# A change to a kernel

A Trainium2 kernel in Tile for eight cores. Each change is traced through the code before it is run; then its result is given, and at the end why.

## The inputs

From the reference program:

~~~python
D_MODEL = 2048
BATCH = 1
SEQ = 512
DEPTH = 1
CHUNK = 64
Q_BLOCK = 128
HEAD_DIM = 64
N_HEADS_DIFF = D_MODEL // (4 * HEAD_DIM)
N_HEADS_SB = D_MODEL // (4 * HEAD_DIM)
N_HEADS_CH = D_MODEL // (4 * HEAD_DIM)
DIFF_WIDTH = N_HEADS_DIFF * 2 * HEAD_DIM
SB_WIDTH = N_HEADS_SB * HEAD_DIM
CH_WIDTH = N_HEADS_CH * HEAD_DIM
MIX_WIDTH = DIFF_WIDTH + SB_WIDTH + CH_WIDTH
QKV_WIDTH = 3 * MIX_WIDTH
LEFT_CHUNKS = 8
BAND = (LEFT_CHUNKS + 1) * CHUNK
MAX_REL = 128
N_REL = (CHUNK - 1) + MAX_REL + 1
D_FF = 5632
CONV_WIDTH = 3
NORM_EPS = 1e-6
SUBLN_EPS = 1e-5
kernel_name = 'hybrid_chunk_causal_diff_sb_band_encoder'
_drawn_inputs = setup_float32
def setup_float32(seed: int = 0) -> dict:
    key = jax.random.key(0)
    ks = jax.random.split(key, 20)
    def nrm(k, shape, scale):
        return jax.random.normal(k, shape, jnp.float32) * scale
    def gain(k, shape):
        return 1.0 + nrm(k, shape, 0.05)
    return {
        'x': nrm(ks[0], (BATCH, SEQ, D_MODEL), 1.0),
        'attn_norm': gain(ks[1], (DEPTH, D_MODEL)),
        'w_qkv': nrm(ks[2], (DEPTH, D_MODEL, QKV_WIDTH), D_MODEL ** -0.5),
        'lambda_q1': nrm(ks[3], (DEPTH, HEAD_DIM), 0.1),
        'lambda_k1': nrm(ks[4], (DEPTH, HEAD_DIM), 0.1),
        'lambda_q2': nrm(ks[5], (DEPTH, HEAD_DIM), 0.1),
        'lambda_k2': nrm(ks[6], (DEPTH, HEAD_DIM), 0.1),
        'diff_subln': gain(ks[7], (DEPTH, 2 * HEAD_DIM)),
        'sb_norm': gain(ks[8], (DEPTH, N_HEADS_SB, HEAD_DIM)),
        'rel_bias': nrm(ks[9], (DEPTH, N_HEADS_CH, N_REL), 0.2),
        'ch_norm': gain(ks[10], (DEPTH, N_HEADS_CH, HEAD_DIM)),
        'w_o': nrm(ks[11], (DEPTH, MIX_WIDTH, D_MODEL), MIX_WIDTH ** -0.5),
        'ffn_norm': gain(ks[12], (DEPTH, D_MODEL)),
        'w_gate': nrm(ks[13], (DEPTH, D_MODEL, D_FF), D_MODEL ** -0.5),
        'w_up': nrm(ks[14], (DEPTH, D_MODEL, D_FF), D_MODEL ** -0.5),
        'conv_w': nrm(ks[15], (DEPTH, CONV_WIDTH, D_FF), CONV_WIDTH ** -0.5),
        'conv_b': nrm(ks[16], (DEPTH, D_FF), 0.02),
        'w_down': nrm(ks[17], (DEPTH, D_FF, D_MODEL), D_FF ** -0.5),
        'final_norm': gain(ks[18], (D_MODEL,)),
    }
def setup_float32(seed=0):
    import zlib
    import numpy as np
    out = dict(_drawn_inputs(seed))
    spreads = {}
    factors = {'lambda_q1': 4.379,
     'lambda_k1': 3.175,
     'lambda_q2': 64.0,
     'sb_norm': 2.939,
     'ch_norm': 2.73,
     'conv_b': 6.856,
     'diff_subln': 4.242,
     'ffn_norm': 3.115}
    for name, (base, spread) in spreads.items():
        noise = np.random.default_rng([zlib.crc32(name.encode()), seed]).standard_normal(out[name].shape)
        drawn = base * np.exp(spread * noise) if base else spread * noise
        out[name] = jnp.asarray(drawn.astype(out[name].dtype))
    for name, factor in factors.items():
        out[name] = (out[name] * factor).astype(out[name].dtype)
    return out
def setup_inputs():
    return {k: jnp.asarray(v).astype(jnp.bfloat16) for k, v in setup_float32(0).items()}
~~~

## The kernel

This version passes the check below.

~~~python
import numpy as np
import concourse.bass as bass
from concourse import mybir
BF = mybir.dt.bfloat16
F32 = mybir.dt.float32
ACT = mybir.ActivationFunctionType
ALU = mybir.AluOpType
AX = mybir.AxisListType
GROUPS = [list(range(8))]
CORES = ("core_a", "core_b", "hbm")
NEG = -30000.0
def input_shard_spec():
    return {
        "w_o": (None, None, CORES),
        "w_gate": (None, None, CORES),
        "w_up": (None, None, CORES),
        "w_down": (None, None, CORES),
        "conv_w": (None, None, CORES),
        "conv_b": (None, CORES),
        "sb_norm": (None, CORES, None),
        "ch_norm": (None, CORES, None),
        "rel_bias": (None, CORES, None),
        "ffn_norm": (None, CORES),
        "final_norm": (CORES,),
    }
def _alibi_table():
    p = np.arange(128)[:, None]
    j = np.arange(512)[None, :]
    dist = np.abs(p - j + 384).astype(np.float32)
    tab = np.stack([-(2.0 ** (-(h + 1))) * dist for h in range(8)]).astype(np.float32)
    mask = (j - 384) // 64 > p // 64
    tab = np.where(mask[None], np.float32(NEG), tab)
    return tab.reshape(8 * 128, 512)
def kernel(tc, ins, outs):
    nc = tc.nc
    PE, DVE, SC, PL, SP = nc.tensor, nc.vector, nc.scalar, nc.gpsimd, nc.sync
    pid = SP.partition_id()
    pid_g = PL.partition_id()
    out = outs[0][0]
    x = ins["x"][0]
    alibi_dram = nc.inline_tensor(_alibi_table(), name="alibi_table")
    relrow_dram = nc.dram_tensor("relrow_scratch", [1, 640], BF)
    SC.preload_act_table_set("natural_log_exp_and_others")
    P = tc.sbuf_pool(name="persist", bufs=1)
    pp = P.__enter__()
    psA_cm = tc.psum_pool(name="ps", bufs=1)
    ps = psA_cm.__enter__()
    def bankA(shape, dt=F32, name="pa"):
        return ps.tile(shape, dt, tag="A", bufs=3, name=name)
    def bankG(shape, dt=F32, name="pg"):
        return ps.tile(shape, dt, tag="G", bufs=4, name=name)
    wo = pp.tile([128, 16, 256], BF, name="wo")
    wgu = pp.tile([128, 16, 1408], BF, name="wgu")
    wd = pp.tile([128, 8, 5, 256], BF, name="wd")
    wd6 = pp.tile([64, 8, 256], BF, name="wd6")
    ygd = [pp.tile([128, 8, 256], BF, name=f"ygd{h}") for h in range(2)]
    ygs = [pp.tile([128, 8, 256], BF, name=f"ygs{h}") for h in range(2)]
    xg = [[pp.tile([128, 8, 256 + 4 * m], BF, name=f"xg{h}_{m}") for m in range(2)] for h in range(2)]
    x1T = pp.tile([128, 2, 512], BF, name="x1T")
    xsend = [[pp.tile([128, 256 + 4 * m], BF, name=f"xsend{h}_{m}") for m in range(2)] for h in range(2)]
    ph1_cm = tc.sbuf_pool(name="ph1", bufs=1)
    p1 = ph1_cm.__enter__()
    w1 = p1.tile([128, 16, 2, 3, 64], BF, name="w1")
    w2 = p1.tile([128, 16, 3, 128], BF, name="w2")
    wd_flat = wd[:].rearrange("p r t d -> p (r t d)")
    x0 = p1.tile([128, 2, 2048], BF, name="x0")
    xs = [x0[:], wd_flat[:, 0:4096].rearrange("p (b d) -> p b d", b=2)]
    hT = [p1.tile([128, 16, 256], BF, name=f"hT{h}") for h in range(2)]
    xcol = p1.tile([128, 4, 256], BF, name="xcol")
    ones_f = pp.tile([128, 128], F32, name="ones_f")
    DVE.memset(ones_f[:], 1.0)
    ident_f = pp.tile([128, 128], F32, name="ident_f")
    PL.affine_select(out=ident_f[:], in_=ones_f[:], pattern=[[-1, 128]], compare_op=ALU.is_equal, fill=0.0, base=0, channel_multiplier=1)
    ident = pp.tile([128, 128], BF, name="ident")
    DVE.tensor_copy(ident[:], ident_f[:])
    anti = pp.tile([128, 128], BF, name="anti")
    PL.affine_select(out=anti[:], in_=ones_f[:], pattern=[[1, 128]], compare_op=ALU.is_equal, fill=0.0, base=-127, channel_multiplier=1)
    anti96 = pp.tile([96, 96], BF, name="anti96")
    PL.affine_select(out=anti96[:], in_=ones_f[0:96, 0:96], pattern=[[1, 96]], compare_op=ALU.is_equal, fill=0.0, base=-95, channel_multiplier=1)
    nones = pp.tile([128, 128], BF, name="nones")
    DVE.memset(nones[:], -1.0)
    negU = pp.tile([128, 128], BF, name="negU")
    PL.affine_select(out=negU[:], in_=nones[:], pattern=[[-1, 128]], compare_op=ALU.is_ge, fill=0.0, base=0, channel_multiplier=1)
    ones_b = pp.tile([128, 128], BF, name="ones_b")
    DVE.memset(ones_b[:], 1.0)
    ones_d = pp.tile([128, 128], BF, name="ones_d")
    DVE.memset(ones_d[:], 1.0 / 128)
    ones_s = pp.tile([128, 128], BF, name="ones_s")
    DVE.memset(ones_s[:], 0.0)
    DVE.memset(ones_s[0:64, 0:64], 1.0 / 64)
    DVE.memset(ones_s[64:128, 64:128], 1.0 / 64)
    onec = pp.tile([128, 1], BF, name="onec")
    DVE.memset(onec[:], 1.0)
    nhalf = pp.tile([128, 2], F32, name="nhalf")
    DVE.memset(nhalf[:], -0.5)
    eps6 = pp.tile([128, 1], F32, name="eps6")
    DVE.memset(eps6[:], 1e-6)
    eps5 = pp.tile([128, 1], F32, name="eps5")
    DVE.memset(eps5[:], 1e-5)
    def load_x(h, c):
        SP.dma_start(
            out=xs[h][:, :, c * 512:(c + 1) * 512],
            in_=x[h * 256:(h + 1) * 256, c * 512:(c + 1) * 512].rearrange("(b p) d -> p b d", p=128),
        )
    wq = ins["w_qkv"][0]
    wq1 = wq[:, 3072:6144].rearrange("(k p) (s c) -> p k s c", p=128, c=512)
    wq2 = wq[:, 0:3072].rearrange("(k p) (s c) -> p k s c", p=128, c=1024)
    def load_w1(c):
        for k in range(4 * c, 4 * c + 4):
            SP.dma_start(out=w1[:, k].rearrange("p t s c -> p (t s) c"), in_=wq1[:, k, :, bass.ds(pid * 64, 64)])
    def load_w2(c):
        for k in range(4 * c, 4 * c + 4):
            SP.dma_start(out=w2[:, k], in_=wq2[:, k, :, bass.ds(pid * 128, 128)])
    grow = pp.tile([16, 128], BF, name="grow")
    SC.dma_start(out=grow[:], in_=ins["attn_norm"][0].rearrange("(k p) -> k p", p=128))
    relb = pp.tile([2, 96], BF, name="relb")
    SC.dma_start(out=relb[:], in_=ins["rel_bias"][0, 0].rearrange("(a p) -> a p", p=96))
    for c in range(4):
        load_x(0, c)
    for c in range(4):
        load_w1(c)
    for c in range(4):
        load_x(1, c)
    for c in range(4):
        load_w2(c)
    alibi = pp.tile([128, 512], BF, name="alibi")
    PL.dma_start(out=alibi[:], in_=alibi_dram[bass.ds(pid_g * 128, 128), :])
    prow = pp.tile([31, 128], BF, name="prow")
    DVE.memset(prow[:], 0.0)
    PL.dma_start(out=prow[2:3, :], in_=ins["diff_subln"][0:1, :])
    PL.dma_start(out=prow[3:4, 0:64], in_=ins["sb_norm"][0, 0:1, :])
    PL.dma_start(out=prow[3:4, 64:128], in_=ins["ch_norm"][0, 0:1, :])
    lamv = pp.tile([128, 4, 64], BF, name="lamv")
    for i, n in enumerate(("lambda_q1", "lambda_k1", "lambda_q2", "lambda_k2")):
        PL.dma_start(out=lamv[:, i, :], in_=ins[n][0:1, :].broadcast_to([128, 64]))
    PL.dma_start(out=prow[4:6, :], in_=ins["ffn_norm"][0].rearrange("(a p) -> a p", p=128))
    for j in range(4):
        cv = ins["conv_w"][0, j, :] if j < 3 else ins["conv_b"][0, :]
        PL.dma_start(out=prow[6 + 5 * j:11 + 5 * j, :], in_=cv[0:640].rearrange("(t p) -> t p", p=128))
    PL.dma_start(out=prow[26:29, 0:64], in_=ins["conv_w"][0, :, 640:704])
    PL.dma_start(out=prow[29:30, 0:64], in_=ins["conv_b"][0:1, 640:704])
    gfin = pp.tile([128, 256], BF, name="gfin")
    PL.dma_start(out=gfin[:], in_=ins["final_norm"].rearrange("(o d) -> o d", o=1).broadcast_to([128, 256]))
    gcol_p = bankG([128, 16], BF, name="gcol_p")
    PE.transpose(gcol_p[:], grow[:], ident[0:16, 0:16])
    gcol_f = pp.tile([128, 16], F32, name="gcol_f")
    DVE.tensor_copy(gcol_f[:], gcol_p[:])
    def cw(j, t, m):
        c = 6 + 5 * j + t if t < 5 else 26 + j
        return prm[0:m, c:c + 1]
    prm = pp.tile([128, 32], F32, name="prm")
    neglam = pp.tile([128, 1], F32, name="neglam")
    gy_f = pp.tile([128, 2], F32, name="gy_f")
    gffn_f = prm[:, 4:6]
    def parameters(after, after2):
        prm_p = bankG([128, 32], BF, name="prm_p")
        tp_ = PE.transpose(prm_p[:, 0:31], prow[:], ident[0:31, 0:31])
        tc.add_manual_dep(tp_.ins, after.ins.name, mybir.DependencyInfo(mybir.DependencyClass.NoSync, mybir.DependencyReason.DATA), reason="order")
        DVE.tensor_copy(prm[:, 0:31], prm_p[:, 0:31])
        lam2 = pp.tile([128, 2, 64], F32, name="lam2")
        l2 = DVE.tensor_tensor(lam2[:], lamv[:, 0:4:2, :], lamv[:, 1:4:2, :], ALU.mult)
        tc.add_manual_dep(l2.ins, after2.ins.name, mybir.DependencyInfo(mybir.DependencyClass.NoSync, mybir.DependencyReason.DATA), reason="order")
        lams = pp.tile([128, 2], F32, name="lams")
        DVE.tensor_reduce(lams[:], lam2[:], AX.X, ALU.add)
        lame = pp.tile([128, 2], F32, name="lame")
        SC.activation(lame[:], lams[:], ACT.Exp)
        DVE.tensor_tensor(neglam[:], lame[:, 1:2], lame[:, 0:1], ALU.subtract)
        DVE.tensor_scalar(neglam[:], neglam[:], -0.2, None, ALU.add)
        DVE.tensor_scalar(gy_f[:, 0:1], prm[:, 2:3], 0.8, None, ALU.mult)
        DVE.tensor_copy(gy_f[:, 1:2], prm[:, 3:4])
    qbc = p1.tile([128, 2, 512], BF, name="qbc")
    qa = p1.tile([128, 2, 512], BF, name="qa")
    for q in (qbc, qa):
        DVE.memset(q[64:128, 0, :], 0.0)
        DVE.memset(q[0:64, 1, :], 0.0)
    kbc = p1.tile([128, 512], BF, name="kbc")
    ka = p1.tile([128, 512], BF, name="ka")
    vbc = p1.tile([128, 4, 2, 64], BF, name="vbc")
    va = p1.tile([128, 4, 128], BF, name="va")
    rb2 = [p1.tile([128, 256], F32, name=f"rb{h}") for h in range(2)]
    rst = [p1.tile([128, 2], F32, name=f"rst{h}") for h in range(2)]
    def broadcast_rows(pool, r, dst):
        rh = pool.tile([128, 2], BF, name="rh", tag="rh", bufs=1)
        DVE.tensor_copy(rh[:], r[:])
        parts = pool.tile([128, 2, 2], F32, name="rpt", tag="rpt", bufs=1)
        DVE.tensor_copy(parts[:, 0, :], rh[:])
        DVE.tensor_tensor(parts[:, 1, :], r[:], rh[:], ALU.subtract)
        dg = pool.tile([128, 2, 2, 128], BF, name="dgr", tag="dgr", bufs=1)
        for l in range(2):
            for b in range(2):
                DVE.tensor_scalar(dg[:, l, b, :], ident[:], parts[:, l, b:b + 1], None, ALU.mult)
        rp = bankG([128, 256], name="rp")
        for l in range(2):
            PE.matmul(rp[:], ones_b[:], dg[:, l].rearrange("p b c -> p (b c)"), start=l == 0, stop=l == 1)
        DVE.tensor_copy(dst[:], rp[:])
    def rms_x(h):
        ssq = p1.tile([128, 2], F32, name=f"ssq{h}")
        for b in range(2):
            SC.activation(wd_flat[:, 4096 + b * 2048:6144 + b * 2048], xs[h][:, b, :], ACT.Square, accum_out=ssq[:, b:b + 1])
        lg = p1.tile([128, 2], F32, name=f"lg{h}")
        SC.activation(lg[:], ssq[:], ACT.Ln, scale=1.0 / 2048, bias=eps6[:])
        SC.activation(rst[h][:], lg[:], ACT.Exp, scale=-0.5)
        broadcast_rows(p1, rst[h], rb2[h])
    def transpose_chunk(h, c):
        tp = ps.tile([128, 4, 256], BF, tag="T", bufs=1, name="tp")
        for j in range(4):
            for b in range(2):
                PE.transpose(tp[:, j, b * 128:(b + 1) * 128], xs[h][:, b, (4 * c + j) * 128:(4 * c + j + 1) * 128], ident[:])
        DVE.tensor_tensor(hT[h][:, 4 * c:4 * c + 4, :], tp[:], gcol_f[:, 4 * c:4 * c + 4].unsqueeze(2).broadcast_to([128, 4, 256]), ALU.mult)
    def qk_chunk(h, g, c, qk):
        for k in range(4 * c, 4 * c + 4):
            if g == 1:
                lq, lk = (w1[:, k, t, 0:2].rearrange("p s c -> p (s c)") for t in range(2))
            else:
                lq, lk = w2[:, k, 0, :], w2[:, k, 1, :]
            st, sp = k == 0, k == 15
            PE.matmul(qk[:, 0, :], lq, hT[h][:, k, :], start=st, stop=sp, skip_group_check=True)
            last = PE.matmul(qk[:, 1, :], lk, hT[h][:, k, :], start=False, stop=sp, skip_group_check=True)
        return last
    def v_chunk(h, g, c, vv):
        for k in range(4 * c, 4 * c + 4):
            rv = w1[:, k, :, 2, :] if g == 1 else w2[:, k, 2, :]
            for b in range(2):
                PE.matmul(vv[:, 2 * h + b, :], hT[h][:, k, b * 128:(b + 1) * 128], rv, start=k == 0 and b == 0 and h == 0, stop=k == 15, skip_group_check=True)
    def qkv_evac(h, g, qk, vv):
        q, kk, v = (qbc, kbc, vbc) if g == 1 else (qa, ka, va)
        cs = slice(h * 256, h * 256 + 256)
        lo, hi = slice(0, 64), slice(64, 128)
        DVE.scalar_tensor_tensor(q[lo, 0, cs], qk[lo, 0, :], 0.125, rb2[h][lo], ALU.mult, ALU.mult)
        if g == 1:
            DVE.tensor_tensor(kk[lo, cs], qk[hi, 0, :], rb2[h][hi], ALU.mult)
            DVE.scalar_tensor_tensor(q[hi, 1, cs], qk[lo, 1, :], 0.125, rb2[h][lo], ALU.mult, ALU.mult)
            d = DVE.tensor_tensor(kk[hi, cs], qk[hi, 1, :], rb2[h][hi], ALU.mult)
        else:
            DVE.scalar_tensor_tensor(q[hi, 1, cs], qk[hi, 0, :], 0.125, rb2[h][hi], ALU.mult, ALU.mult)
            d = DVE.tensor_tensor(kk[:, cs], qk[:, 1, :], rb2[h][:], ALU.mult)
        for b in range(2):
            o = v[:, 2 * h + b]
            if g == 1:
                o = o.rearrange("p s c -> p (s c)")
            SC.activation(o, vv[:, 2 * h + b, :], ACT.Copy, scale=rst[h][:, b:b + 1])
        return d
    def qkv_tiles():
        return bankA([128, 2, 256], name="qk")
    def v_tile():
        return bankA([128, 4, 128], name="vv")
    def band_table():
        relc = pp.tile([96, 2], BF, name="relc")
        relc_p = bankG([96, 2], BF, name="relc_p")
        PE.transpose(relc_p[:], relb[:], ident[0:2, 0:2])
        DVE.tensor_copy(relc[:], relc_p[:])
        relp = bankG([1, 192], name="relp")
        PE.matmul(relp[:, 0:96], relc[:, 1:2], anti96[:], start=True, stop=True)
        PE.matmul(relp[:, 96:192], relc[:, 0:1], anti96[:], start=False, stop=True, skip_group_check=True)
        relrow = pp.tile([1, 640], BF, name="relrow")
        DVE.memset(relrow[:], 1.0)
        DVE.tensor_copy(relrow[:, 383:575], relp[:])
        DVE.tensor_scalar(relrow[:, 0:383], relrow[:, 0:383], relrow[:, 383:384], None, ALU.mult)
        DVE.tensor_scalar(relrow[:, 575:640], relrow[:, 575:640], relrow[:, 574:575], None, ALU.mult)
        SC.dma_start(out=relrow_dram[:, :], in_=relrow[:])
        band = pp.tile([128, 512], BF, name="band")
        src = relrow_dram[0:1, 0:512]
        SC.dma_start(out=band[:], in_=bass.AP(src.tensor, src.offset, [[1, 128], [1, 512]]))
        PL.memset(band[64:128, 448:512], NEG)
        return band
    def stick_breaking(h, oT):
        blocks = [(0, 256), (1, 128)] if h == 0 else [(0, 256), (1, 256), (2, 256), (3, 128)]
        tiles = [blocks[i:i + 2] for i in range(0, len(blocks), 2)]
        where = {}
        zs, sps = [], []
        for ti, bl in enumerate(tiles):
            W = sum(w for _, w in bl)
            z = bankG([128, W], name="z")
            off = 0
            for i, (kb, w) in enumerate(bl):
                PE.matmul(z[:, off:off + w], kbc[:, kb * 128:(kb + 1) * 128], qbc[:, 0, h * 256 + 256 - w:h * 256 + 256], start=i == 0, stop=True, skip_group_check=True)
                where[kb] = (ti, off, w)
                off += w
            zs.append(z)
        for ti, bl in enumerate(tiles):
            W = sum(w for _, w in bl)
            e = p1.tile([128, 512], F32, name="sbe", tag="sbe", bufs=2)
            DVE.tensor_scalar(e[:, :W], zs[ti][:], 40.0, None, ALU.min)
            SC.activation(e[:, :W], e[:, :W], ACT.Exp)
            SC.activation(e[:, :W], e[:, :W], ACT.Ln, bias=1.0)
            sp = p1.tile([128, 512], BF, name="sbsp", tag="sbsp", bufs=2)
            DVE.tensor_tensor(sp[:, :W], zs[ti][:], e[:, :W], ALU.max)
            sps.append(sp)
        def diag_off(kb):
            return where[kb][1] + (128 if kb == 2 * h + 1 and where[kb][2] == 256 else 0)
        def mask(t, kb):
            d = t[:, diag_off(kb):diag_off(kb) + 128]
            PL.affine_select(out=d, in_=d, pattern=[[1, 128]], compare_op=ALU.is_gt, fill=0.0, base=0, channel_multiplier=-1)
        for kb in (2 * h, 2 * h + 1):
            mask(sps[where[kb][0]], kb)
        for kb, w in blocks:
            ti, off, _ = where[kb]
            PE.matmul(zs[ti][:, off:off + w], negU[:], sps[ti][:, off:off + w], start=False, stop=True, skip_group_check=True)
            for kb2, w2_ in blocks[kb + 1:]:
                t2, o2, _ = where[kb2]
                PE.matmul(zs[ti][:, off + w - w2_:off + w], nones[:], sps[t2][:, o2:o2 + w2_], start=False, stop=True, skip_group_check=True)
        aas = []
        for ti, bl in enumerate(tiles):
            W = sum(w for _, w in bl)
            a = p1.tile([128, 512], BF, name="sba", tag="sba", bufs=2)
            SC.activation(a[:, :W], zs[ti][:], ACT.Exp)
            aas.append(a)
        for kb in (2 * h, 2 * h + 1):
            mask(aas[where[kb][0]], kb)
        for n, (kb, w) in enumerate(blocks):
            ti, off, _ = where[kb]
            PE.matmul(oT[0:64, 256 - w:256], vbc[:, kb, 0, :], aas[ti][:, off:off + w], start=n == 0, stop=n == len(blocks) - 1, skip_group_check=True)
    def softmax_block(i, maps, table, flipm, kk, name, bank=bankG):
        W = (i + 1) * 128
        nm = len(maps)
        negm = p1.tile([128, 2], F32, name=name + "m", tag=name + "m", bufs=2)
        ls = p1.tile([128, 2], F32, name=name + "l", tag=name + "l", bufs=2)
        e = p1.tile([128, nm, 512], BF, name=name + "e", tag=name + "e", bufs=2)
        joint = nm * W <= 512
        banks = bank if isinstance(bank, (list, tuple)) else [bank] * nm
        if joint:
            s = banks[0]([128, nm, W], name="s")
            tiles = [(s, m) for m in range(nm)]
        else:
            tiles = [(banks[m]([128, 1, W], name="s"), 0) for m in range(nm)]
        pt = tiles[0][0][:].rearrange("p m w -> p (m w)")[:, 0:W]
        dg = p1.tile([128, 2, 128], BF, name=name + "d", tag=name + "d", bufs=2)
        pts = p1.tile([128, 512], BF, name=name + "p", tag=name + "p", bufs=2)
        def scores():
            for m, q in enumerate(maps):
                s, j = tiles[m]
                PE.matmul(s[:, j, :], q[:, i * 128:(i + 1) * 128], kk[:, 0:W], start=j == 0, stop=False, skip_group_check=True)
                PE.matmul(s[:, j, :], flipm[:], table[:, 384 - i * 128:512], start=False, stop=True, skip_group_check=True)
                if not joint:
                    DVE.tensor_reduce(negm[:, m:m + 1], s[:, 0, :], AX.X, ALU.max, negate=True)
            if joint:
                DVE.tensor_reduce(negm[:, 0:nm], tiles[0][0][:], AX.X, ALU.max, negate=True)
            for m in range(nm):
                s, j = tiles[m]
                SC.activation(e[:, m, :W], s[:, j, :], ACT.Exp, bias=negm[:, m:m + 1], accum_out=ls[:, m:m + 1])
            rl = p1.tile([128, 2], F32, name=name + "r", tag=name + "r", bufs=2)
            DVE.reciprocal(rl[:, 0:nm], ls[:, 0:nm])
            if nm == 2:
                DVE.tensor_tensor(rl[:, 1:2], rl[:, 1:2], neglam[:], ALU.mult)
            for m in range(nm):
                DVE.tensor_scalar(dg[:, m, :], ident[:], rl[:, m:m + 1], None, ALU.mult)
        def normalise():
            first = True
            for kb in range(i + 1):
                for m in range(nm):
                    PE.matmul(pt[:, kb * 128:(kb + 1) * 128], e[:, m, kb * 128:(kb + 1) * 128], dg[:, m, :], start=first, stop=True, skip_group_check=True)
                    first = False
            if nm == 2:
                DVE.tensor_copy(pts[:, :W], pt)
            else:
                SC.activation(pts[:, :W], pt, ACT.Copy)
        return scores, normalise, pts
    def band_attention(h, oT):
        for i in (2 * h, 2 * h + 1):
            scores, normalise, pts = softmax_block(i, [qbc[:, 1, :]], band, anti, kbc, "c")
            scores()
            normalise()
            o = (i % 2) * 128
            for kb in range(i + 1):
                PE.matmul(oT[64:128, o:o + 128], vbc[:, kb, 1, :], pts[:, kb * 128:(kb + 1) * 128], start=kb == 0 and i % 2 == 0, stop=kb == i, skip_group_check=True)
    def diff_block(i, oT, bank):
        scores, normalise, pts = softmax_block(i, [qa[:, 0, :], qa[:, 1, :]], alibi, ident, ka, "a", bank)
        def values():
            o = (i % 2) * 128
            for kb in range(i + 1):
                PE.matmul(oT[:, o:o + 128], va[:, kb, :], pts[:, kb * 128:(kb + 1) * 128], start=kb == 0 and i % 2 == 0, stop=kb == i, skip_group_check=True)
        return scores, normalise, values
    def head_norm(oT, ones, eps, g, ysend):
        sq = p1.tile([128, 256], BF, name="sq", tag="sq", bufs=2)
        SC.activation(sq[:], oT[:], ACT.Square)
        ss = bankG([128, 256], name="ss")
        PE.matmul(ss[:], ones[:], sq[:], start=True, stop=True)
        r = p1.tile([128, 256], F32, name="rr", tag="rr", bufs=1)
        SC.activation(r[:], ss[:], ACT.Ln, bias=eps[:])
        SC.activation(r[:], r[:], ACT.Exp, scale=-0.5)
        DVE.scalar_tensor_tensor(ysend[:], oT[:], g, r[:], ALU.mult, ALU.mult)
    korder = list(range(0, 16, 2)) + list(range(1, 16, 2))
    def ffn_matmul(h, t):
        gu = bankA([128, 2, 256], name="gu")
        for n, k in enumerate(korder):
            xk = xg[h][k % 2][:, k // 2, 0:256]
            if t < 5:
                for i in range(2):
                    PE.matmul(gu[:, i, :], wgu[:, k, i * 768 + t * 128:i * 768 + (t + 1) * 128], xk, start=n == 0 and i == 0, stop=n == 15, skip_group_check=True)
            else:
                PE.matmul(gu[:, 0, :], wgu[:, k, 640:768], xk, start=n == 0, stop=n == 15)
        return gu
    ys_d = [p1.tile([128, 256], BF, name=f"ysd{h}") for h in range(2)]
    ys_s = [p1.tile([128, 256], BF, name=f"yss{h}") for h in range(2)]
    with tc.collective(replica_groups=GROUPS, shared_outs=[t[:] for t in ygd + ygs + xg[0] + xg[1]], sems=8) as cc:
        def send(dst, src, sem):
            inc = cc.remote_dma_broadcast_einops(dst[:], src[:], remote_sem=sem, repeat="R p f -> S p R f")
            cc.wait_inc(sem, inc, acquire=[dst[:]])
        class OutProj:
            def __init__(self, h):
                self.h = h
                self.sq = p1.tile([128, 2, 256], BF, name="sqx", tag="sqx", bufs=1)
                self.xo = [bankG([128, 256], name="xo") for _ in range(2)]
            def residual(self, m):
                for b in range(2):
                    PE.matmul(self.xo[m][:, b * 128:(b + 1) * 128], xcol[:, 2 * self.h + b, m * 128:(m + 1) * 128], ident[:], start=b == 0, stop=False, skip_group_check=True)
            def heads(self, m, diff):
                src, base = (ygd, 0) if diff else (ygs, 8)
                for r in range(8):
                    PE.matmul(self.xo[m][:], wo[:, base + r, m * 128:(m + 1) * 128], src[self.h][:, r, :], start=False, stop=diff and r == 7, skip_group_check=True)
            def done(self, m):
                h, xo = self.h, self.xo[m]
                DVE.tensor_scalar(xsend[h][m][:, 0:256], xo[:], gffn_f[:, m:m + 1], None, ALU.mult)
                if m == 0:
                    send(xg[h][0], xsend[h][0], cc.sems[4 + 2 * h])
                SC.activation(self.sq[:, m, :], xo[:], ACT.Square)
                SC.activation(x1T[:, m, h * 256:h * 256 + 256], xo[:], ACT.Copy)
            def sumsq(self):
                h = self.h
                s1 = bankG([128, 2], name="s1")
                for m in range(2):
                    for b in range(2):
                        PE.matmul(s1[:, b:b + 1], self.sq[:, m, b * 128:(b + 1) * 128], onec[:], start=b == 0 and m == 0, stop=m == 1, skip_group_check=True)
                DVE.tensor_copy(xsend[h][1][:, 256:258], s1[:])
                DVE.tensor_tensor(xsend[h][1][:, 258:260], s1[:], xsend[h][1][:, 256:258], ALU.subtract)
                send(xg[h][1], xsend[h][1], cc.sems[5 + 2 * h])
        qk1, vv1 = qkv_tiles(), v_tile()
        transpose_chunk(0, 0)
        band = band_table()
        for c in range(1, 4):
            transpose_chunk(0, c)
        for c in range(4):
            last = qk_chunk(0, 1, c, qk1)
            v_chunk(0, 1, c, vv1)
        rms_x(0)
        parameters(last, qkv_evac(0, 1, qk1, vv1))
        paced = []
        def pace(d, n=3):
            if len(paced) >= n:
                tc.add_manual_dep(d.ins, paced[-n].ins.name, mybir.DependencyInfo(mybir.DependencyClass.Sync, mybir.DependencyReason.DATA), reason="pace")
            paced.append(d)
        SP.dma_start(out=xcol[:], in_=x[:, bass.ds(pid * 256, 256)].rearrange("(b p) d -> p b d", p=128))
        wo_d = ins["w_o"][0]
        SP.dma_start(out=wo[:, 0:8, :], in_=wo_d[0:1024, :].rearrange("(r p) d -> p r d", p=128))
        SP.dma_start(out=wo[0:64, 8:16, :], in_=wo_d[1024:1536, :].rearrange("(r p) d -> p r d", p=64))
        SP.dma_start(out=wo[64:128, 8:16, :], in_=wo_d[1536:2048, :].rearrange("(r p) d -> p r d", p=64))
        for c in range(8):
            rows, ks = slice(c * 256, (c + 1) * 256), slice(2 * c, 2 * c + 2)
            pace(SP.dma_start(out=wgu[:, ks, 0:704], in_=ins["w_gate"][0, rows, :].rearrange("(k p) f -> p k f", p=128)))
            pace(SP.dma_start(out=wgu[:, ks, 768:1408], in_=ins["w_up"][0, rows, 0:640].rearrange("(k p) f -> p k f", p=128)))
            pace(SP.dma_start(out=wgu[:, ks, 704:768], in_=ins["w_up"][0, rows, 640:704].rearrange("(k p) f -> p k f", p=128)))
        oTd = [None, None]
        oTs = [None, None]
        def attention_sc(h):
            oTs[h] = bankG([128, 256], name="oTs")
            stick_breaking(h, oTs[h])
            band_attention(h, oTs[h])
            head_norm(oTs[h], ones_s, eps6, gy_f[:, 1:2], ys_s[h])
            send(ygs[h], ys_s[h], cc.sems[2 * h])
        def attention_d(h):
            oTd[h] = ps.tile([128, 256], F32, tag="T", bufs=1, name="oTd")
            for i in (2 * h, 2 * h + 1):
                for step in diff_block(i, oTd[h], bankA):
                    step()
            head_norm(oTd[h], ones_d, eps5, gy_f[:, 0:1], ys_d[h])
            send(ygd[h], ys_d[h], cc.sems[2 * h + 1])
        qk3 = qkv_tiles()
        for c in range(4):
            transpose_chunk(1, c)
            qk_chunk(1, 1, c, qk3)
        rms_x(1)
        attention_sc(0)
        for c in range(4):
            v_chunk(1, 1, c, vv1)
        qkv_evac(1, 1, qk3, vv1)
        wdd = ins["w_down"][0].rearrange("(r f) d -> r f d", r=8)
        for r in range(8):
            pace(SP.dma_start(out=wd[:, r], in_=wdd[r, 0:640, :].rearrange("(t p) d -> p t d", p=128)))
        pace(SP.dma_start(out=wd6[:], in_=wdd[:, 640:704, :].rearrange("r p d -> p r d")))
        attention_sc(1)
        qk2, vv2 = qkv_tiles(), v_tile()
        for c in range(4):
            qk_chunk(0, 2, c, qk2)
        for c in range(4):
            v_chunk(0, 2, c, vv2)
        qkv_evac(0, 2, qk2, vv2)
        attention_d(0)
        qk4 = qkv_tiles()
        for c in range(4):
            qk_chunk(1, 2, c, qk4)
            v_chunk(1, 2, c, vv2)
        qkv_evac(1, 2, qk4, vv2)
        with tc.manual_schedule(engines={mybir.EngineType.PE}):
            oTd[1] = ps.tile([128, 256], F32, tag="T", bufs=1, name="oTd")
            o0 = OutProj(0)
            for m in range(2):
                o0.residual(m)
            o0.heads(0, False)
            sc2, nm2, vl2 = diff_block(2, oTd[1], [bankA, bankA])
            sc3, nm3, vl3 = diff_block(3, oTd[1], [bankA, bankG])
            sc2()
            sc3()
            o0.heads(1, False)
            nm2()
            o0.heads(0, True)
            o0.done(0)
            vl2()
            nm3()
            o0.heads(1, True)
            o0.done(1)
            vl3()
            o0.sumsq()
            o1 = OutProj(1)
            for m in range(2):
                o1.residual(m)
            o1.heads(0, False)
            head_norm(oTd[1], ones_d, eps5, gy_f[:, 0:1], ys_d[1])
            send(ygd[1], ys_d[1], cc.sems[3])
            o1.heads(1, False)
            gus = [ffn_matmul(0, 0)]
            o1.heads(0, True)
            o1.done(0)
            o1.heads(1, True)
            o1.done(1)
            o1.sumsq()
    ph1_cm.__exit__(None, None, None)
    ph2_cm = tc.sbuf_pool(name="ph2", bufs=1, reuse_waits="tile")
    p2 = ph2_cm.__enter__()
    actg = [[p2.tile([128 if t < 5 else 64, 8, 256], BF, name=f"ag{h}_{t}") for t in range(6)] for h in range(2)]
    og = [p2.tile([128, 8, 258], BF, name=f"og{i}") for i in range(4)]
    with tc.collective(replica_groups=GROUPS, shared_outs=[t[:] for a in actg for t in a] + [t[:] for t in og], sems=16) as cc:
        def send2(dst, src, sem):
            inc = cc.remote_dma_broadcast_einops(dst[:], src[:], remote_sem=sem, repeat="R p f -> S p R f")
            cc.wait_inc(sem, inc, acquire=[dst[:]])
        rbx = [p2.tile([128, 256], F32, name=f"rbx{h}") for h in range(2)]
        halo = [p2.tile([128, 2], BF, name=f"halo{t}") for t in range(6)]
        def rms_x1(h):
            st = p2.tile([128, 2], F32, name="st", tag="st", bufs=2)
            DVE.tensor_reduce(st[:], xg[h][1][:, :, 256:260].rearrange("p r (l b) -> p b r l", b=2), AX.XY, ALU.add)
            DVE.tensor_scalar(st[:], st[:], 1.0 / 2048, 1e-6, ALU.mult, ALU.add)
            PL.tensor_tensor(st[:], st[:], nhalf[:], ALU.pow)
            broadcast_rows(p2, st, rbx[h])
        def ffn_act(h, t, gu):
            m = 128 if t < 5 else 64
            g = p2.tile([128, 2, 258], BF, name="gs", tag="gs", bufs=3)
            if h == 0:
                DVE.memset(g[0:m, 0, 0:2], 0.0)
            else:
                DVE.tensor_copy(g[0:m, 0, 0:2], halo[t][0:m, :])
            if t < 5:
                DVE.tensor_tensor(g[:, :, 2:258], gu[:], rbx[h][:].unsqueeze(1).broadcast_to([128, 2, 256]), ALU.mult)
            else:
                DVE.tensor_tensor(g[0:64, 0, 2:258], gu[0:64, 0, :], rbx[h][0:64], ALU.mult)
                DVE.tensor_tensor(g[0:64, 1, 2:258], gu[64:128, 0, :], rbx[h][64:128], ALU.mult)
            if h == 0:
                DVE.tensor_copy(halo[t][0:m, :], g[0:m, 0, 256:258])
            c = p2.tile([128, 256], BF, name="cs", tag="cs", bufs=3)
            DVE.tensor_scalar(c[0:m], g[0:m, 0, 2:258], cw(2, t, m), None, ALU.mult)
            DVE.scalar_tensor_tensor(c[0:m], g[0:m, 0, 1:257], cw(1, t, m), c[0:m], ALU.mult, ALU.add)
            DVE.scalar_tensor_tensor(c[0:m], g[0:m, 0, 0:256], cw(0, t, m), c[0:m], ALU.mult, ALU.add)
            s = p2.tile([128, 256], BF, name="ss", tag="ss", bufs=3)
            SC.activation(s[0:m], c[0:m], ACT.Silu, bias=cw(3, t, m))
            a = p2.tile([128, 256], BF, name="as", tag="as", bufs=6)
            DVE.tensor_tensor(a[0:m], s[0:m], g[0:m, 1, 2:258], ALU.mult)
            send2(actg[h][t], a[0:m], cc.sems[h * 6 + t])
        def down_tile(i):
            h, b = i // 2, i % 2
            cs = slice(b * 128, b * 128 + 128)
            dn = bankA([128, 256], name="dn")
            first = True
            for t in range(5):
                for r in range(8):
                    PE.matmul(dn[:], actg[h][t][:, r, cs], wd[:, r, t, :], start=first, stop=False)
                    first = False
            for m in range(2):
                PE.matmul(dn[:, m * 128:(m + 1) * 128], x1T[:, m, i * 128:(i + 1) * 128], ident[:], start=False, stop=False, skip_group_check=True)
            for r in range(8):
                PE.matmul(dn[:], actg[h][5][:, r, cs], wd6[:, r, :], start=False, stop=r == 7)
            os_ = p2.tile([128, 258], BF, name="os", tag="os", bufs=2)
            jk = p2.tile([128, 256], BF, name="jk", tag="jk", bufs=2)
            sf = p2.tile([128, 1], F32, name="sf", tag="sf", bufs=2)
            SC.activation(jk[:], dn[:], ACT.Square, accum_out=sf[:])
            DVE.tensor_copy(os_[:, 256:257], sf[:])
            DVE.tensor_tensor(os_[:, 257:258], sf[:], os_[:, 256:257], ALU.subtract)
            DVE.tensor_tensor(os_[:, 0:256], dn[:], gfin[:], ALU.mult)
            send2(og[i], os_, cc.sems[12 + i])
        def final_tile(i):
            st = p2.tile([128, 1], F32, name="fst", tag="fst", bufs=2)
            DVE.tensor_reduce(st[:], og[i][:, :, 256:258], AX.XY, ALU.add)
            DVE.tensor_scalar(st[:], st[:], 1.0 / 2048, 1e-6, ALU.mult, ALU.add)
            PL.tensor_tensor(st[:], st[:], nhalf[:, 0:1], ALU.pow)
            o = p2.tile([128, 8, 256], BF, name="fo", tag="fo", bufs=2)
            DVE.tensor_scalar(o[:, 0:5, :], og[i][:, 0:5, 0:256], st[:], None, ALU.mult)
            SC.activation(o[:, 5:8, :], og[i][:, 5:8, 0:256], ACT.Copy, scale=st[:])
            SP.dma_start(out=out[i * 128:(i + 1) * 128, :], in_=o[:].rearrange("p r d -> p (r d)"))
        with tc.manual_schedule():
            tiles = [(h, t) for h in range(2) for t in range(6)]
            for n, ht in enumerate(tiles):
                if n + 1 < len(tiles):
                    gus.append(ffn_matmul(*tiles[n + 1]))
                if n in (0, 2):
                    rms_x1(n // 2)
                ffn_act(*ht, gus[n])
            for i in range(4):
                down_tile(i)
                if i:
                    final_tile(i - 1)
            final_tile(3)
    ph2_cm.__exit__(None, None, None)
    psA_cm.__exit__(None, None, None)
    P.__exit__(None, None, None)
~~~

## The check

Each version is built for the chip and then run in the instruction-level simulator with its race detector on. The run must end, and the outputs must be finite and agree with the reference within bounds. A version can fail by a data race, a semaphore race, a deadlock, NaN or inf, wrong values, a read of memory that it has not written, or a refusal by the build. The simulator fills memory that was never written with NaN and refuses most reads of bytes that still belong to an earlier tile. Tile gives a tile its slot at its first write; tiles of one tag take their slots in the order in which the code first writes them, while other ready work may be reordered; a deadlock over slots is found when the kernel is built.

## Change 1, to the kernel above

~~~diff
--- before.py
+++ after.py
@@ -117,10 +117,9 @@
     SC.dma_start(out=relb[:], in_=ins["rel_bias"][0, 0].rearrange("(a p) -> a p", p=96))
     for c in range(4):
         load_x(0, c)
+        load_x(1, c)
     for c in range(4):
         load_w1(c)
-    for c in range(4):
-        load_x(1, c)
     for c in range(4):
         load_w2(c)
     alibi = pp.tile([128, 512], BF, name="alibi")
@@ -177,7 +176,7 @@
     ka = p1.tile([128, 512], BF, name="ka")
     vbc = p1.tile([128, 4, 2, 64], BF, name="vbc")
     va = p1.tile([128, 4, 128], BF, name="va")
-    rb2 = [p1.tile([128, 256], F32, name=f"rb{h}") for h in range(2)]
+    rb2 = [pp.tile([128, 256], F32, name=f"rb{h}") for h in range(2)]
     rst = [p1.tile([128, 2], F32, name=f"rst{h}") for h in range(2)]
     def broadcast_rows(pool, r, dst):
         rh = pool.tile([128, 2], BF, name="rh", tag="rh", bufs=1)
@@ -202,7 +201,7 @@
         SC.activation(rst[h][:], lg[:], ACT.Exp, scale=-0.5)
         broadcast_rows(p1, rst[h], rb2[h])
     def transpose_chunk(h, c):
-        tp = ps.tile([128, 4, 256], BF, tag="T", bufs=1, name="tp")
+        tp = bankG([128, 4, 256], BF, name="tp")
         for j in range(4):
             for b in range(2):
                 PE.transpose(tp[:, j, b * 128:(b + 1) * 128], xs[h][:, b, (4 * c + j) * 128:(4 * c + j + 1) * 128], ident[:])
@@ -390,6 +389,12 @@
             else:
                 PE.matmul(gu[:, 0, :], wgu[:, k, 640:768], xk, start=n == 0, stop=n == 15)
         return gu
+    def rms_x1(h, pool):
+        st = pool.tile([128, 2], F32, name="st", tag="st", bufs=2)
+        DVE.tensor_reduce(st[:], xg[h][1][:, :, 256:260].rearrange("p r (l b) -> p b r l", b=2), AX.XY, ALU.add)
+        DVE.tensor_scalar(st[:], st[:], 1.0 / 2048, 1e-6, ALU.mult, ALU.add)
+        PL.tensor_tensor(st[:], st[:], nhalf[:], ALU.pow)
+        broadcast_rows(pool, st, rb2[h])
     ys_d = [p1.tile([128, 256], BF, name=f"ysd{h}") for h in range(2)]
     ys_s = [p1.tile([128, 256], BF, name=f"yss{h}") for h in range(2)]
     with tc.collective(replica_groups=GROUPS, shared_outs=[t[:] for t in ygd + ygs + xg[0] + xg[1]], sems=8) as cc:
@@ -424,16 +429,21 @@
                 DVE.tensor_copy(xsend[h][1][:, 256:258], s1[:])
                 DVE.tensor_tensor(xsend[h][1][:, 258:260], s1[:], xsend[h][1][:, 256:258], ALU.subtract)
                 send(xg[h][1], xsend[h][1], cc.sems[5 + 2 * h])
-        qk1, vv1 = qkv_tiles(), v_tile()
+        qk1, qk3, vv1 = qkv_tiles(), qkv_tiles(), v_tile()
         transpose_chunk(0, 0)
+        transpose_chunk(1, 0)
         band = band_table()
         for c in range(1, 4):
             transpose_chunk(0, c)
+            transpose_chunk(1, c)
+        rms_x(0)
+        rms_x(1)
         for c in range(4):
-            last = qk_chunk(0, 1, c, qk1)
+            qk_chunk(0, 1, c, qk1)
+            last = qk_chunk(1, 1, c, qk3)
             v_chunk(0, 1, c, vv1)
-        rms_x(0)
-        parameters(last, qkv_evac(0, 1, qk1, vv1))
+            v_chunk(1, 1, c, vv1)
+        qkv_evac(0, 1, qk1, vv1)
         paced = []
         def pace(d, n=3):
             if len(paced) >= n:
@@ -464,15 +474,8 @@
                     step()
             head_norm(oTd[h], ones_d, eps5, gy_f[:, 0:1], ys_d[h])
             send(ygd[h], ys_d[h], cc.sems[2 * h + 1])
-        qk3 = qkv_tiles()
-        for c in range(4):
-            transpose_chunk(1, c)
-            qk_chunk(1, 1, c, qk3)
-        rms_x(1)
         attention_sc(0)
-        for c in range(4):
-            v_chunk(1, 1, c, vv1)
-        qkv_evac(1, 1, qk3, vv1)
+        parameters(last, qkv_evac(1, 1, qk3, vv1))
         wdd = ins["w_down"][0].rearrange("(r f) d -> r f d", r=8)
         for r in range(8):
             pace(SP.dma_start(out=wd[:, r], in_=wdd[r, 0:640, :].rearrange("(t p) d -> p t d", p=128)))
@@ -518,10 +521,12 @@
             send(ygd[1], ys_d[1], cc.sems[3])
             o1.heads(1, False)
             gus = [ffn_matmul(0, 0)]
+            rms_x1(0, p1)
             o1.heads(0, True)
             o1.done(0)
             o1.heads(1, True)
             o1.done(1)
+            gus.append(ffn_matmul(0, 1))
             o1.sumsq()
     ph1_cm.__exit__(None, None, None)
     ph2_cm = tc.sbuf_pool(name="ph2", bufs=1, reuse_waits="tile")
@@ -532,14 +537,7 @@
         def send2(dst, src, sem):
             inc = cc.remote_dma_broadcast_einops(dst[:], src[:], remote_sem=sem, repeat="R p f -> S p R f")
             cc.wait_inc(sem, inc, acquire=[dst[:]])
-        rbx = [p2.tile([128, 256], F32, name=f"rbx{h}") for h in range(2)]
         halo = [p2.tile([128, 2], BF, name=f"halo{t}") for t in range(6)]
-        def rms_x1(h):
-            st = p2.tile([128, 2], F32, name="st", tag="st", bufs=2)
-            DVE.tensor_reduce(st[:], xg[h][1][:, :, 256:260].rearrange("p r (l b) -> p b r l", b=2), AX.XY, ALU.add)
-            DVE.tensor_scalar(st[:], st[:], 1.0 / 2048, 1e-6, ALU.mult, ALU.add)
-            PL.tensor_tensor(st[:], st[:], nhalf[:], ALU.pow)
-            broadcast_rows(p2, st, rbx[h])
         def ffn_act(h, t, gu):
             m = 128 if t < 5 else 64
             g = p2.tile([128, 2, 258], BF, name="gs", tag="gs", bufs=3)
@@ -548,10 +546,10 @@
             else:
                 DVE.tensor_copy(g[0:m, 0, 0:2], halo[t][0:m, :])
             if t < 5:
-                DVE.tensor_tensor(g[:, :, 2:258], gu[:], rbx[h][:].unsqueeze(1).broadcast_to([128, 2, 256]), ALU.mult)
+                DVE.tensor_tensor(g[:, :, 2:258], gu[:], rb2[h][:].unsqueeze(1).broadcast_to([128, 2, 256]), ALU.mult)
             else:
-                DVE.tensor_tensor(g[0:64, 0, 2:258], gu[0:64, 0, :], rbx[h][0:64], ALU.mult)
-                DVE.tensor_tensor(g[0:64, 1, 2:258], gu[64:128, 0, :], rbx[h][64:128], ALU.mult)
+                DVE.tensor_tensor(g[0:64, 0, 2:258], gu[0:64, 0, :], rb2[h][0:64], ALU.mult)
+                DVE.tensor_tensor(g[0:64, 1, 2:258], gu[64:128, 0, :], rb2[h][64:128], ALU.mult)
             if h == 0:
                 DVE.tensor_copy(halo[t][0:m, :], g[0:m, 0, 256:258])
             c = p2.tile([128, 256], BF, name="cs", tag="cs", bufs=3)
@@ -596,10 +594,10 @@
         with tc.manual_schedule():
             tiles = [(h, t) for h in range(2) for t in range(6)]
             for n, ht in enumerate(tiles):
-                if n + 1 < len(tiles):
-                    gus.append(ffn_matmul(*tiles[n + 1]))
-                if n in (0, 2):
-                    rms_x1(n // 2)
+                if n + 2 < len(tiles):
+                    gus.append(ffn_matmul(*tiles[n + 2]))
+                if n == 2:
+                    rms_x1(1, p2)
                 ffn_act(*ht, gus[n])
             for i in range(4):
                 down_tile(i)
~~~

### Trace

1. The diff in order:
 - Loads: `load_x(1, c)` moves ahead of `load_w1`, all on the SP queue. It writes `xs[1]`, which is `wd_flat[:, 0:4096]`.
 - `rb2` moves from `p1` to `pp`: two tiles of 1024 bytes per partition.
 - `transpose_chunk`: `tp` moves from tag T (1 slot) to tag G (4 slots).
 - A new `rms_x1(h, pool)` writes `rb2[h]`; the `p2` version and `rbx` go away.
 - Prologue: `qk1`, `qk3` and `vv1` take three tag A tiles. Both halves are transposed, normed and projected together.
 - `parameters(...)` leaves its place after `qkv_evac(0, 1, ...)`. It now follows `attention_sc(0)` and wraps `qkv_evac(1, 1, ...)`.
 - Tail: `rms_x1(0, p1)` and `gus.append(ffn_matmul(0, 1))` join the PE-scheduled block.
 - `ffn_act` reads `rb2` instead of `rbx`.
 - Final loop: prefetch distance two, and `rms_x1(1, p2)` at `n == 2`.

2. Loads. Does early `xs[1]` data collide with the squares scratch? `rms_x` writes `wd_flat[:, 4096 + b * 2048:6144 + b * 2048]`, so columns 4096 to 8191, against 0 to 4095 for `xs[1]`. The tile has 8·5·256 = 10240 columns. The ranges are disjoint. The later `wd` loads overwrite both ranges after their readers in program order, so the tracked dependencies hold them back.

3. Tag G for `tp`. The shape [128, 4, 256] in bf16 is 2048 bytes, exactly one bank. Eight calls happen, with `gcol_p`, `relc_p`, `relp` and two `rp` among them. Each `tp` is released by its own `DVE.tensor_tensor` into `hT`, which needs only `gcol_f`. `gcol_f` is written earlier through `gcol_p`. No holder waits for a later G tile, so four slots rotate.

4. Tag A in the prologue. `qk1`, `qk3`, `vv1` fill slots 0, 1, 2. Is a fourth A tile needed before one is freed? `attention_sc(0)` uses `bankG` only: `oTs`, two or fewer `z`, one `s`, `ss`. The next A tiles, `qk2, vv2`, come after `qkv_evac(1, 1, qk3, vv1)`, which ends the use of `qk3` and `vv1`; `qk1` ends at `qkv_evac(0, 1, ...)`. No cycle there.

5. Accumulation bits in `vv1` with interleaved halves. `start=k == 0 and b == 0 and h == 0` is true only for the first matmul, h=0, k=0, b=0, column block 0. The PSUM page of the Trainium skill states that this clears the bits of the whole bank over the written quadrants and that later matmuls overwrite where the bit is clear. At c=0, `v_chunk(1, ...)` writes blocks 2 and 3 with clear bits and overwrites; k=1 onward adds. At k=7 and k=15 every block only adds. `qk1` and `qk3` are in separate banks. The sums are sound.

6. `rb2[h]` reuse. The projection values are written by `rms_x(0)` and `rms_x(1)` before both evacuations, and the last attention readers are `qkv_evac(0, 2, ...)` and `qkv_evac(1, 2, ...)`. `rms_x1(0, p1)` writes `rb2[0]` later in program order, and `rms_x1(1, p2)` writes `rb2[1]` at n=2, ahead of the first `ffn_act(1, ...)` at n=6. Each write is ahead of its FFN read and behind its attention reads. `pp` outlives `p1`.

7. The moved `parameters`. It is the sole writer of `prm`, `neglam` and `gy_f`: `DVE.tensor_scalar(gy_f[:, 0:1], prm[:, 2:3], ...)` and `DVE.tensor_copy(gy_f[:, 1:2], prm[:, 3:4])`. Who reads these before the new call? `neglam` is read in `softmax_block` only when `nm == 2`, hence in `diff_block`, first through `attention_d(0)`, which is later. `gffn_f` is read in `OutProj.done`, later. `gy_f` is read in `attention_sc(h)`:
 `head_norm(oTs[h], ones_s, eps6, gy_f[:, 1:2], ys_s[h])`.
 The new code has `attention_sc(0)` on the line directly above `parameters(last, qkv_evac(1, 1, qk3, vv1))`.

8. Does any other line fill `gy_f[:, 1:2]` earlier? The tile is made by `gy_f = pp.tile([128, 2], F32, name="gy_f")`, with no memset. The two lines in `parameters` are the only writes. Could the scheduler lift `parameters` above the read? Dependencies follow the order in which instructions are traced: the read in `head_norm` is traced first, so the later copy to `gy_f` is a write after that read and must stay behind it. Thus for h=0 the instruction `DVE.scalar_tensor_tensor(ysend[:], oT[:], g, r[:], ...)` takes its per-partition scalar from 128 × 4 bytes that nothing has written. In the old order `parameters` ran before `attention_sc(0)`, which is the order the move removed. For h=1, `attention_sc(1)` comes after the new call and is served.

9. Does the manual dependency in `parameters` turn this into a cycle? `tp_` waits behind `last`, a projection matmul, and `l2` behind `qkv_evac(1, 1)`. Neither depends on anything that needs `gy_f` to be new. No cycle arises.

10. Tail. `ffn_matmul(0, 0)` and `(0, 1)` take A tiles once the `sc2` and `sc3` tiles are released through `pts`. `rms_x1(0, p1)` takes one G tile beside the two `xo` tiles of `o1`; `ss` is released by its Ln and `s1` comes afterwards, so at most four are live. `xg[0][1]` has been acquired by `o0.sumsq()`'s send. In the loop at n=0, `gus` holds tiles 0, 1 and adds 2, making three live A tiles; at n=9 it adds tile 11; at n=10 and 11 nothing is added. Tile n+2 reuses the slot of tile n−1, whose `ffn_act` has been emitted. It fits three slots.

11. New operands. `PL.tensor_tensor(st, st, nhalf, ALU.pow)` stays in SBUF, so GpSimd touches no PSUM. `st` adds 64 bytes to `p1`, while `rbx` frees 2 KiB in the second phase.

12. Weighing. The layout, bank and slot changes close. The read of `gy_f[:, 1:2]` in the first `head_norm` precedes its only writer on every schedule. The bytes would be unwritten, and NaN in `ys_s[0]` would only follow from that read. The forecast is a read of memory that was never written.

Verdict before the run: it reads memory that it has not written, or goes out of bounds (chance of passing: 3 in 100).

### Result

The version read memory that it had not written, or went out of bounds.

~~~text
concourse.bass_interp.WorkerFailure: Worker process crashed during simulation: 1 (exit code 1), 2 (exit code 1), 3 (exit code 1), 4 (exit code 1), 5 (exit code 1), 6 (exit code 1), 7 (exit code 1), 8 (exit code 1)
Worker 1 raised RuntimeError: Attempt to read data for sbuf tensor gy_f_232 (id: 52) accessed memory that's uninitialized
(The other workers' errors are in this exception's `raised`, and on stderr.)
~~~

## Trying a fix

Steps 7 and 8 found it: worker 1's `gy_f_232` is `gy_f`, whose column 1 the `head_norm` of `attention_sc(0)` reads before `parameters` writes it. The repair must put `parameters` ahead of that call; `qkv_evac(0, 1, qk1, vv1)` already supplies its second anchor there.

~~~diff
--- before.py
+++ after.py
@@ -444,5 +444,5 @@
             v_chunk(0, 1, c, vv1)
             v_chunk(1, 1, c, vv1)
-        qkv_evac(0, 1, qk1, vv1)
+        parameters(last, qkv_evac(0, 1, qk1, vv1))
         paced = []
         def pace(d, n=3):
@@ -476,5 +476,5 @@
             send(ygd[h], ys_d[h], cc.sems[2 * h + 1])
         attention_sc(0)
-        parameters(last, qkv_evac(1, 1, qk3, vv1))
+        qkv_evac(1, 1, qk3, vv1)
         wdd = ins["w_down"][0].rearrange("(r f) d -> r f d", r=8)
         for r in range(8):
~~~

`parameters` now writes both columns of `gy_f` before any reader is traced, and both its anchors, `last` and the evacuation of half 0, precede it. `prm_p` takes a tag G slot after the two `rp` tiles, which their copies free, so no cycle forms. No tile is added. The remaining risk is a fault in the unreached tail, where three tag A slots serve the deeper prefetch; the slot count there closes. Chance of passing: 88 in 100.

The patched version passed the check.

The pass confirms that `parameters` traced before `attention_sc(0)` supplies `gy_f` in time, and that the tail which the first failure left unreached runs. The patched version was not run on a chip. The patch cures the fault. It gives up only the move of `parameters` behind `attention_sc(0)`; the joint transposes, norms and projections and the deeper prefetch stay. The code also allows the call anywhere between `qkv_evac(0, 1, qk1, vv1)` and `attention_sc(0)`.

## Why change 1 failed

The deciding rule comes from the stated check: a version can fail by a read of memory that it has not written, as `head_norm` here reads `gy_f[:, 1:2]`. Dependencies are recorded in traced order, so a copy traced after a read becomes a write after that read and cannot supply it. Before the change, the order of two calls protected the column: `parameters` was traced ahead of `attention_sc(0)`.

A chip would be harmed as well: by the code's order, the half-0 stick-breaking and band outputs would be scaled by whatever bytes lay there and broadcast to all cores (not run).

The trace in hindsight. The forecast was right. Steps 7 and 8 decided it, and both hold.

Step 3 is false in "Eight calls happen, with `gcol_p`, `relc_p`, `relp` and two `rp` among them": the eight calls of `transpose_chunk` make eight `tp` tiles, and those five G tiles come in addition, 13 in all.

Step 4 is false in "one `s`": `band_attention(0, ...)` calls `softmax_block` for i = 0 and i = 1, so two `s` tiles are made. All of them are still `bankG` tiles, so its conclusion about tag A stands.

Step 10 is inexact in "released through `pts`": `pt` lies in the first tile of each block, and the second tag A tile of `sc2` has its last reader in the `ACT.Exp` of `scores`. Each tile still has a reader that frees it before the matmuls of the tail need its slot, so the slot count stands.

Step 11 leaves out a cost in "`rbx` frees 2 KiB in the second phase": `rb2` now lies in `pp` and holds the same 2 KiB through that phase, so nothing is gained there.

The patched version passed with the load order, the slots, the reuse of `rb2` and the tail as the change left them, which settles the remaining doubts for the simulator.

To carry over. When a call that fills parameter tiles moves past other calls, list every tile it alone writes and check that the first traced read of each column, including reads inside helpers such as `head_norm`, still comes after it.
